# A change to a kernel

A Trainium2 kernel in raw Bass. Each change is traced through the code before it is run; then its result is given, and at the end why.

## The inputs

From the reference program:

~~~python
D_MODEL = 1024
BATCH = 1
SEQ = 256
DEPTH = 1
HEAD_DIM = 64
MOBA_HEADS = 8
NSA_HEADS = 8
NSA_GROUPS = 2
NSA_HPG = NSA_HEADS // NSA_GROUPS
N_HEADS_TOTAL = MOBA_HEADS + NSA_HEADS
MOBA_WIDTH = MOBA_HEADS * HEAD_DIM
NSA_WIDTH = NSA_HEADS * HEAD_DIM
NSA_KV_WIDTH = NSA_GROUPS * HEAD_DIM
MOBA_BLOCK = 256
MOBA_TOPK = 3
CMP_LEN = 32
CMP_STRIDE = 16
CMP_HIDDEN = 256
SEL_BLOCK = 64
SEL_TOPN = 16
WINDOW = 512
NUM_BUCKETS = 32
MAX_DISTANCE = 1024
Q_CHUNK = 64
EPS = 1e-6
NEG = -1e30
BIG = 1e30
SPLIT_SIZES = (MOBA_WIDTH, MOBA_WIDTH, MOBA_WIDTH, MOBA_WIDTH, NSA_WIDTH, NSA_KV_WIDTH, NSA_KV_WIDTH, NSA_KV_WIDTH, NSA_KV_WIDTH, NSA_KV_WIDTH, NSA_KV_WIDTH, 3 * NSA_HEADS, NSA_WIDTH, 2 * D_MODEL)
IN_WIDTH = sum(SPLIT_SIZES)
DEPTH_2 = 2
GRID_W = 64
CTX_LEN = 256
N_Q_HEADS = 8
N_KV_HEADS = 2
ATTN_WIDTH = N_Q_HEADS * HEAD_DIM
KV_WIDTH = 2 * N_KV_HEADS * HEAD_DIM
CONV_CH = D_MODEL - ATTN_WIDTH
CONF_K = 31
ROPE_AXIS_DIM = HEAD_DIM // 2
Q_BLOCK = 128
def setup_inputs(seed=0):
    out = dict(first_inputs(seed))
    for name, value in second_inputs(seed + 1).items():
        if name != "x":
            out[name + "_2"] = value
    for name, value in third_inputs(seed + 2).items():
        if name != "x":
            out[name + "_3"] = value
    return out
def setup_inputs(seed=0):
    import zlib
    import numpy as np
    out = dict(_drawn_inputs(seed))
    spreads = {}
    factors = {'q_norm_a': 2.928,
     'k_norm_a': 3.3,
     'q_norm_b': 4.051,
     'k_norm_cmp': 5.12,
     'k_norm_sel': 4.935,
     'k_norm_win': 4.574,
     'cmp_pos_k': 5.923,
     'cmp_pos_v': 2.68,
     'ev_q_g_2': 8.0,
     'ev_k_g_2': 8.0,
     'ev_ln_b_2': 4.265,
     'mem_norm_3': 8.0,
     'gla_gate_b_3': 3.329,
     'gla_out_norm_3': 13.427,
     'mem_qk_norm_3': 8.0,
     'conv_b_3': 2.91}
    for name, (base, spread) in spreads.items():
        noise = np.random.default_rng([zlib.crc32(name.encode()), seed]).standard_normal(out[name].shape)
        drawn = base * np.exp(spread * noise) if base else spread * noise
        out[name] = jnp.asarray(drawn.astype(out[name].dtype))
    for name, factor in factors.items():
        out[name] = (out[name] * factor).astype(out[name].dtype)
    return out
~~~

## The kernel

This version passes the check below. Parts that the changes do not touch are left out, as marked.

~~~python
from contextlib import ExitStack
import math
import numpy as np
import concourse.bass as bass
from concourse import mybir
F32 = mybir.dt.float32
ALU = mybir.AluOpType
ACT = mybir.ActivationFunctionType
AX = mybir.AxisListType
D = 1024
S = 256
P = 128
HD = 64
EPS = 1e-6
MASKED = 1e30
# ... lines 16 to 20 left out
FF_TILES = FF3 // P
CONF_K = 31
ATT_SCALE = HD ** -0.5
ARENA = 15408
def buckets_causal():
    n = np.arange(S)
    nf = np.maximum(n, 16).astype(np.float32)
# ... lines 28 to 31 left out
    nf = np.maximum(n, 1).astype(np.float32)
# ... lines 33 to 51 left out
    row, col = (t // 64).astype(np.float32), (t % 64).astype(np.float32)
# ... lines 53 to 60 left out
    at, where = 0, {}
# ... lines 62 to 79 left out
CONST, CONST_AT = constants()
# ... lines 81 to 84 left out
ROWS = [
# ... lines 86 to 90 left out
def offsets(table):
    at, out = 0, {}
# ... lines 93 to 96 left out
COL_AT, N_COLS = offsets(COLS)
ROW_AT = [offsets(t) for t in ROWS]
N_ROWS = max(n for _, n in ROW_AT)
WEIGHTS = ["x", "w_in", "cmp_w1_k", "cmp_w1_v", "cmp_w2_k", "cmp_w2_v", "rel_bias", "w_branch_a", "w_branch_b",
           "w_out", "ctx_2", "ada_w_2", "ev_w_in_2", "ev_w_out_2", "sc_w_in_2", "sc_w_out_2", "moe_w_r_2",
# ... lines 102 to 107 stand in the diff
    def signals(self, *names):
        self.n += 1
        for name in names:
            assert name not in self.at, name
            self.at[name] = self.n
        return self.sem, 1
    def after(self, name):
        return self.sem, self.planned[name] if self.planned is not None else 1
    def latest(self):
        return self.sem, self.n
def rows_of(w, k0, k1, c0, c1):
    return w[k0 * P:k1 * P, c0:c1].rearrange("(k p) n -> p k n", p=P)
def weight_chunks(A):
# ... lines 121 to 123 left out
    def whole(name, w, k0, k1, c0, c1):
        chunk(name, k1 - k0, c1 - c0, (0, rows_of(w, k0, k1, c0, c1)))
# ... lines 126 to 154 left out
    sc = A["sc_w_in_2"][0]
    for i in range(8):
        chunk(f"sc{i}", 8, 384, *[(P * j, rows_of(sc, 0, 8, 1024 * j + P * i, 1024 * j + P * i + P)) for j in range(3)])
    for i in range(2):
# ... lines 159 to 173 stand in the diff
def program(nc, A, out, planned):
    planned = planned or {}
    chunks = weight_chunks(A)
# ... lines 177 to 179 left out
    for name in names:
        n, _, _, pieces = chunks[name]
# ... lines 182 to 184 left out
    with ctx:
        def sb(name, shape, dt=F32):
            return ctx.enter_context(nc.sbuf_tensor(name, shape, dt))
        def sem(name):
            return ctx.enter_context(nc.semaphore(name))
        ring = sb("ring", [P, RING, SLOT])
        x = sb("x_sb", [P, 2, D])
        xn = sb("xn", [P, 2, D])
        hT = sb("hT", [P, 8, S])
        const = sb("const", [P, CONST.shape[1]])
        cols = sb("cols", [P, N_COLS])
        rows = sb("rows", [P, N_ROWS])
        arena = sb("arena", [P, ARENA])
        s_buf = sb("s_buf", [P, 2, 512])
        p_buf = sb("p_buf", [P, 2, 512])
        pT_buf = sb("pT_buf", [P, 2, 512])
        row_min = sb("row_min", [P, 64])
        row_sum = sb("row_sum", [P, 64])
        stats = sb("stats", [P, 128])
        small = sb("small", [P, 512])
# ... lines 205 to 207 left out
        bank = [ctx.enter_context(nc.psum_tensor(f"bank{b}", [P, 512], F32)) for b in range(8)]
        def view(at, *shape):
            n = int(np.prod(shape))
            assert at + n <= ARENA, (at, shape)
            v = arena[:, at:at + n]
            if len(shape) == 2:
                return v.rearrange("p (a b) -> p a b", b=shape[1])
            if len(shape) == 3:
                return v.rearrange("p (a b c) -> p a b c", b=shape[1], c=shape[2])
            return v
        def constant(name, p=P):
            at, n = CONST_AT[name]
            return const[0:p, at:at + n]
        def col(name, i=0, n=None):
            at, width = COL_AT[name]
            return cols[:, at + i:at + i + (n or 1)]
        def row(block, name, i=0, n=None, p=P):
            at, width = ROW_AT[block][0][name]
            return rows[0:p, at + i:at + i + (n or width)]
# ... lines 227 to 229 left out
        pe_s, act_s, dve_s, pool_s, sp_s = (Steps(sem(f"{e}_steps"), planned.get(e)) for e in ("pe", "act", "dve", "pool", "sp"))
# ... lines 231 to 234 left out
        scratch = nc.dram_tensor("bias_rows", (2, 16, 512), F32, kind="Internal").ap()
        block = ctx.enter_context(nc.Block())
        ident = constant("ident")
        def slot(name):
            n, kt, width, _ = chunks[name]
# ... lines 240 to 242 left out
        def waits(eng, *marks):
            for steps, name in marks:
                eng.wait_ge(*steps.after(name))
        freed = {}
        def claim(*banks):
            for b in banks:
                for steps, name in freed.pop(b, ()):
# ... lines 250 to 262 stand in the diff
            for t in range(2):
                v.tensor_scalar(dst[:, t, :], src[:, t, :], stats[:, 4 + t:5 + t], None, ALU.mult)\
                    .then_inc(*dve_s.signals(f"{tag}.xn{t}"))
        def head_norm_dve(tag, buf, n_heads, gain, width=HD, scale=None, before=(), scratch_to=None, p=P, tiles=2):
            v = nc.vector
            waits(v, *before)
# ... lines 269 to 294 left out
        def norm_pool(tag):
            rstd_pool(tag, stats[:, 0:2], stats[:, 2:4], stats[:, 4:6], D)
        def head_norm_pool(tag, n_heads, width=HD, p=P, tiles=2):
            rstd_pool(tag, *[stats[0:p, 16 + 24 * i:16 + 24 * i + tiles * n_heads] for i in range(3)], width)
        def turn_pe(tag, items, before=(), tokens=P, tiles=2):
            waits(nc.tensor, *before)
            for i, (src, dst, _, _) in enumerate(items):
                p, b = i // 2, 6 + (i // 2) % 2
                if i % 2 == 0:
                    claim(b)
                for t in range(tiles):
                    n = dst.shape[0]
                    at = 256 * (i % 2) + P * t
                    ins = nc.tensor.transpose(bank[b][0:n, at:at + tokens], src(t), constant("ident", tokens)[:, 0:tokens])
                if i % 2 or i == len(items) - 1:
                    ins.then_inc(*pe_s.signals(f"{tag}.T{p}"))
                    lend(b, ((act_s, dve_s)[p % 2], f"{tag}.e{p}"))
        def turn_evac(tag, items, parity, before=(), tokens=P, tiles=2):
# ... lines 313 to 337 left out
        def turned(tag, items):
            n = (len(items) + 1) // 2
            return [((act_s, dve_s)[p % 2], f"{tag}.e{p}") for p in range(max(0, n - 2), n)]
        def feature_items(src, dst, n, scale=None, shift=None):
            return [(lambda t, k=k: src[:, t, P * k:P * k + P], dst[:, k, :], scale(k) if scale else None,
                     shift(k) if shift else None) for k in range(n)]
        def pair_items(src, dst, n, scale=None):
            return feature_items(src, dst, n, (lambda k: scale) if scale is not None else None)
        def twice_dve(tag, src, dst, heads, before=()):
# ... lines 347 to 356 left out
        def dense_pe(name, lhsT, chunk=None, by=(act_s, dve_s), before=(), c0=0, n=None, last=True, M=P):
# ... lines 358 to 371 left out
        def dense_T_pe(name, rhs, blocks, by=(dve_s, dve_s), before=()):
# ... lines 373 to 385 left out
        def copy_acc(name, dst, tiles, before=()):
            for t in tiles:
                eng, steps = ((nc.scalar, act_s), (nc.vector, dve_s))[t]
                waits(eng, *before)
                eng.wait_ge(*pe_s.after(f"{name}.acc{t}"))
                d = dst(t)
                src = bank[acc_banks(name) + t][:, 0:d.shape[-1]]
                ins = nc.scalar.activation(d, src, ACT.Copy) if t == 0 else nc.vector.tensor_copy(d, src)
                ins.then_inc(*steps.signals(f"{name}.free{t}"))
        def attention_pe(tag, units, before=(), o_banks=4, also=None):
# ... lines 396 to 436 left out
        def attention_act(tag, units, before=(), o_banks=4, also=None):
# ... lines 438 to 460 left out
        def attention_dve(tag, units, before=(), o_banks=4, also=None):
# ... lines 462 to 496 left out
                        v.scalar_tensor_tensor(out=u["dst"], in0=src, scalar=f, in1=u["dst"], op0=ALU.mult, op1=ALU.add)\
                            .then_inc(*dve_s.signals(f"{tag}.o{j}"))
                    else:
                        v.tensor_scalar(u["dst"], src, f, None, ALU.mult).then_inc(*dve_s.signals(f"{tag}.o{j}"))
                if also:
                    also(i)
        def unit(q, k, v, keys, dst, bias=None, valid=None, factor=None, add=False):
# ... lines 504 to 507 left out
        def residual_dve(name, half, gate=None):
            v = nc.vector
            for t in range(2):
                v.wait_ge(*pe_s.after(f"{name}.acc{t}"))
                src = bank[acc_banks(name) + t][:, 0:512]
                dst = x[:, t, 512 * half:512 * half + 512]
                if gate is not None:
                    tmp = s_buf[:, t, :]
                    v.tensor_tensor(tmp, src, gate[:, 512 * half:512 * half + 512], ALU.mult).then_inc(*dve_s.signals(f"{name}.free{t}"))
                    v.wait_ge(*dve_s.latest())
                    v.tensor_tensor(dst, dst, tmp, ALU.add).then_inc(*dve_s.signals(f"{name}.x{t}"))
                else:
                    v.tensor_tensor(dst, dst, src, ALU.add).then_inc(*dve_s.signals(f"{name}.free{t}", f"{name}.x{t}"))
        acc_order = ([f"in{i}" for i in IN_ORDER] + [f"gm{i}" for i in range(4)]
                     + [f"branch_{w}{i}" for w in "ab" for i in range(2)] + ["out1_0", "out1_1"]
# ... lines 523 to 530 stand in the diff
        p1 = view(0, 2, W1)
# ... lines 532 to 534 left out
        kwinT = rows[:, 384:896].rearrange("p (k s) -> p k s", s=S)
# ... lines 536 to 556 left out
        for h in range(8):
            g, lo = h // 4, HD * (h % 2)
            for t in range(2):
                keys = P * (t + 1)
                dst = p1[:, t, QB + HD * h:QB + HD * h + HD]
                gate = [p1[:, t, GB + 3 * h + i:GB + 3 * h + i + 1] for i in range(3)]
# ... lines 563 to 615 left out
        load_n.update(x=16, const=16, cols=16, rows=16, side=16 * 5, bias=32)
# ... lines 617 to 672 left out
            def head_norm(name, c0, heads, piece):
                v.wait_ge(*dve_s.latest())
                v.wait_ge(*act_s.after(f"in{piece}.free0"))
                head_norm_dve(name, p1[:, :, c0:c0 + HD * heads], heads, row(0, name), scratch_to=s_buf)
# ... lines 677 to 770 left out
            def project(i, before=()):
                dense_pe(f"in{i}", lambda k: hT[:, k, :], before=before)
# ... lines 773 to 837 left out
        s_side2 = {n: sem(f"loaded_{n}") for n in ("ctx", "w_r", "rows1", "rows2", "bias3", "mem", "gate_w")}
        def loaded2(eng, name, times=1):
            eng.wait_ge(s_side2[name], 16 * times)
# ... lines 841 to 1294 left out
        def final_norm_dve():
# ... lines 1296 to 1298 left out
            g = row(1, "final_g_2")
            for t in range(2):
                v.tensor_tensor(x[:, t, :], xn[:, t, :], g, ALU.mult).then_inc(*dve_s.signals(f"final.x{t}"))
            v.wait_ge(*dve_s.latest())
# ... lines 1303 to 1316 stand in the diff
        diff_items = pair_items(p3[0][:, :, 0:768], dqT, 6, -ATT_SCALE) + pair_items(p3[0][:, :, 768:1536], dkT, 6)
        mix_items = [feature_items(p3[l][:, :, 0:768], hT, 6) + feature_items(p3[l][:, :, MQ[l]:MQ[l] + 256], hT[:, 6:8], 2) for l in range(2)]
        diff_units = []
        for h in range(6):
            for t in range(2):
                keys = P * (t + 1)
                for m in range(2):
                    diff_units.append(unit(pair(dqT, 2 * h + m, t), pair(dkT, 2 * h + m)[:, 0:keys],
                                           [p3[0][:, k, 1536 + P * h:1536 + P * h + P] for k in range(t + 1)], keys,
                                           p3[0][:, t, P * h:P * h + P], bias=reversed_bias(table3, h, t, keys),
                                           factor=minus_lam if m else None, add=bool(m)))
        mem_units = [[unit(pair(mqT[l], h, t), pair(mkT[l], h), [mkv[l][:, k, 256 + HD * h:256 + HD * h + HD] for k in range(2)], S,
                           p3[l][:, t, MQ[l] + HD * h:MQ[l] + HD * h + HD]) for h in range(4) for t in range(2)] for l in range(2)]
# ... lines 1330 to 1378 stand in the diff
                for h in range(NH3):
# ... lines 1380 to 1386 stand in the diff
                    if i >= 2:
                        t_.wait_ge(*dve_s.after(f"scoreT{i - 2}"))
                    q0 = slice(P * t, P * t + P)
                    t_.matmul(bank[4 + i % 2][:, 0:P], kieT[:, h, q0], qeT[:, h, q0], start=True, stop=True, skip_group_check=True)
                    t_.matmul(bank[4 + i % 2][:, P:2 * P], keT[:, h, q0], qieT[:, h, q0], start=True, stop=True, skip_group_check=True)\
                        .then_inc(*pe_s.signals(f"score{i}"))
                if i >= 1:
# ... lines 1394 to 1400 left out
                    for n in range(max(1, 2 * t), 2 * t + 2):
                        lo = 64 * (n % 2)
                        ins = t_.matmul(out_[lo:lo + 64, 0:DV], qeT[:, h, 64 * n:64 * n + 64], state[n][:, h, :], start=False, stop=True,
                                        skip_group_check=True)
                    ins.then_inc(*pe_s.signals(f"gla pv{j}"))
            for b in range(4):
# ... lines 1407 to 1459 stand in the diff
            for n in (1, 2):
                v.wait_ge(*pe_s.after(f"kv{n}"))
                v.wait_ge(*dve_s.latest())
                for h in range(NH3):
# ... lines 1464 to 1469 stand in the diff
                    v.wait_ge(*pe_s.after(f"score{i}"))
                    if i >= 2:
                        v.wait_ge(*pe_s.after(f"gla pv{i - 2}"))
                    for lo in (0, 64):
                        hi = lo + 64
                        v.tensor_copy(scoreT[i % 2][lo:hi, lo:hi], bank[4 + i % 2][lo:hi, lo:hi]).then_inc(*dve_s.signals())
# ... lines 1476 to 1488 left out
            v.wait_ge(*act_s.after("silu r"))
            v.tensor_tensor(p[:, :, 0:768], p[:, :, 0:768], p[:, :, 1536:2304], ALU.mult).then_inc(*dve_s.signals("mixed1"))
# ... lines 1491 to 1493 left out
        def ffn_pe(l):
            t_ = nc.tensor
            tag = f"hf{l}"
# ... lines 1497 to 1502 stand in the diff
                name = f"down{l}_{c}"
                await_chunk(t_, name)
# ... lines 1505 to 1518 left out
        def ffn_act(l):
# ... lines 1520 to 1523 left out
            for i in range(n + 1):
                if i < n:
                    name = f"up{l}_{i}"
                    if i >= 2:
                        a.wait_ge(*dve_s.after(f"up{l}_{i - 2}.c"))
# ... lines 1529 to 1532 left out
                if i >= 1:
# ... lines 1534 to 1539 stand in the diff
            norm_dve(f"nf{l}", x, xn)
            turn_evac(f"hf{l}", hf_items[l], 1)
            v.wait_ge(*pe_s.after(f"hf{l}.T3"))
            for b in range(2):
                v.memset(up_buf[b][:, :, 0:2], 0.0).then_inc(*dve_s.signals(*([f"up{l}.zero"] if b else [])))
            for i in range(n + 1):
                if i < n:
                    v.wait_ge(*act_s.after(f"up{l}_{i}.free1"))
                    v.wait_ge(*dve_s.latest())
                    for tap in range(3):
                        for j in range(4):
# ... lines 1551 to 1555 left out
                            else:
                                v.wait_ge(dve_s.sem, dve_s.n - 3)
                                ins = v.scalar_tensor_tensor(out=dst, in0=src, scalar=w, in1=dst, op0=ALU.mult, op1=ALU.add)
                            ins.then_inc(*dve_s.signals(*([f"up{l}_{i}.c"] if tap == 2 and j == 3 else [])))
                if i >= 1:
# ... lines 1561 to 1566 stand in the diff
                    dst = x[:, t, 512 * half:512 * half + 512]
                    v.tensor_tensor(dst, dst, bank[2 * half + t][:, :], ALU.add).then_inc(*dve_s.signals(f"down{l}.x{half}{t}"))
# ... lines 1569 to 1682 stand in the diff
                sp.dma_start(slot(name)[:, :, c0:c0 + src.shape[2]], src).then_inc(landed[n % RING], 16)
        def moe_parts(l):
            return [f"moe{l}_{e}{w}" for e in range(N_EXPERTS) for w in ("g0", "g1", "u0", "u1", "d0", "d1")]
# ... lines 1686 to 1703 left out
        def _(sp):
# ... lines 1705 to 1772 left out
        A = {n: nc.dram_tensor(f"in_{n}", a.shape, mybir.dt.from_np(a.dtype), kind="ExternalInput").ap() for n, a in arrays.items()}
        out = nc.dram_tensor("out", (1, S, D), F32, kind="ExternalOutput").ap()
        return nc, program(nc, A, out, planned)
    _, planned = written(None)
    nc, _ = written(planned)
    r = run_bass_kernel_spmd(nc, [{f"in_{n}": a for n, a in arrays.items()}], core_ids=[0])
    return r.results[0]["out"]
~~~

## The check

Each version is built for the chip and then run in the instruction-level simulator with its race detector on. The run must end, and the outputs must be finite and agree with the reference within bounds. A version can fail by a data race, a semaphore race, a deadlock, NaN or inf, wrong values, a read of memory that it has not written, or a refusal by the build. The simulator fills memory that was never written with NaN and refuses most reads of bytes that still belong to an earlier tile. The race detector takes semaphore waits and drains, with what follows from them, as order. Queue order serves between TensorE's matmuls and transposes, except in the row-tile case below; on another engine it does not order a compute instruction's write after an earlier compute instruction's read, whatever the distance. It also counts as data races, when nothing orders them, two engines on one PSUM bank and 32-partition quadrant, reads included; two matmuls from different row tiles of one tiling mode into one bank and quadrant; and two Pool instructions in which different Q7 cores both read or both write the same 16 partitions, the cores being counted from each operand's start partition. A wait on an engine's compute instruction covers its earlier compute instructions. Most reads of SBUF or PSUM bytes last written under another tensor's name are refused, padding included.

## Change 1, to the kernel above

~~~diff
--- before.py
+++ after.py
@@ -102,6 +102,8 @@
            "moe_w_gate_2", "moe_w_up_2", "moe_w_down_2", "mem_3", "rel_bias_3", "w_in_diff_3", "w_in_gla_3",
            "gla_gate_w_3", "w_mem_kv_3", "w_out_3", "w_up_3", "w_down_3"]
 IN_ORDER = (5, 0, 1, 4, 6, 2, 3, 7)
+ORDER3 = ((4, 0, 1, 2, 3), (4, 5, 0, 1, 3, 2))
+MEMKV1_AFTER = 7
 class Steps:
     def __init__(self, sem, planned):
         self.sem, self.planned, self.n, self.at = sem, planned, 0, {}
@@ -159,15 +161,18 @@
         whole(f"sc_out{i}", A["sc_w_out_2"][0], 0, 8, 512 * i, 512 * i + 512)
     moe(1)
     for l, (name, w, width) in enumerate((("diff", "w_in_diff_3", 2560), ("gla", "w_in_gla_3", 2576))):
-        whole(f"memkv{l}", A["w_mem_kv_3"][l], 0, 8, 0, 512)
-        for i in range(-(-width // 512)):
+        for i in ORDER3[l]:
             whole(f"{name}{i}", A[w][0], 0, 8, 512 * i, min(512 * i + 512, width))
+            if (l, i) == (0, 0):
+                whole("memkv0", A["w_mem_kv_3"][0], 0, 8, 0, 512)
         for i in range(2):
             whole(f"out3_{l}_{i}", A["w_out_3"][l], 0, 8, 512 * i, 512 * i + 512)
         up = A["w_up_3"][l]
         for i in range(FF_TILES // 2):
             chunk(f"up{l}_{i}", 8, 512, (0, rows_of(up, 0, 8, 256 * i, 256 * i + 256)),
                   (256, rows_of(up, 0, 8, FF3 + 256 * i, FF3 + 256 * i + 256)))
+            if (l, i) == (0, MEMKV1_AFTER):
+                whole("memkv1", A["w_mem_kv_3"][1], 0, 8, 0, 512)
         for i in range(6):
             whole(f"down{l}_{i}", A["w_down_3"][l], 4 * i, min(4 * i + 4, FF_TILES), 0, 1024)
     return chunks
@@ -250,13 +255,15 @@
                     nc.tensor.wait_ge(*steps.after(name))
         def lend(b, *marks):
             freed[b] = marks
-        def norm_dve(tag, src, dst, before=()):
+        def norm_dve(tag, src, dst, before=(), squares=None):
             waits(nc.vector, *before)
             v = nc.vector
             if dve_s.n:
                 v.wait_ge(*dve_s.latest())
             for t in range(2):
-                v.tensor_tensor_reduce(out=dst[:, t, :], in0=src[:, t, :], in1=src[:, t, :], scale=1.0, scalar=0.0,
+                if squares is not None:
+                    v.wait_ge(*dve_s.latest())
+                v.tensor_tensor_reduce(out=dst[:, t, :] if squares is None else squares, in0=src[:, t, :], in1=src[:, t, :], scale=1.0, scalar=0.0,
                                        op0=ALU.mult, op1=ALU.add, accum_out=stats[:, t:t + 1]).then_inc(*dve_s.signals())
             dve_s.at[f"{tag}.ss"] = dve_s.n
             v.wait_ge(*pool_s.after(f"{tag}.rstd"))
@@ -523,8 +530,11 @@
                      + ["ev_glu0", "ev_glu1", "ev_q", "ev_ctx", "ev_own", "ev_out0", "ev_out1"]
                      + [f"sc{i}" for i in range(8)] + ["sc_out0", "sc_out1"])
         for l, name in enumerate(("diff", "gla")):
-            acc_order += [f"memkv{l}"] + [f"{name}{i}" for i in range((5, 6)[l])] + [f"out3_{l}_{i}" for i in range(2)]
-            acc_order += [f"up{l}_{i}" for i in range(FF_TILES // 2)]
+            for i in ORDER3[l]:
+                acc_order += [f"{name}{i}"] + (["memkv0"] if (l, i) == (0, 0) else [])
+            acc_order += [f"out3_{l}_{i}" for i in range(2)]
+            for i in range(FF_TILES // 2):
+                acc_order += [f"up{l}_{i}"] + (["memkv1"] if (l, i) == (0, MEMKV1_AFTER) else [])
         flat_xn = xn[:, :, :].rearrange("p t n -> p (t n)")
         QA, KA, VA, ZA, QB, KC, KSEL, VSEL, KWIN, VWIN, GB, ZB, W1 = (
             0, 512, 1024, 1536, 2048, 2560, 2816, 2944, 3072, 3200, 3328, 3352, 3864)
@@ -1303,14 +1313,16 @@
         WIDTH3 = (2560, 2576)
         MQ = (2304, 2320)
         p3 = [view(0, 2, w) for w in WIDTH3]
-        mem_raw = [view(10496, 2, D), view(9504, 2, D)]
+        mem_raw = [view(10496, 2, D), view(9760, 2, D)]
+        hmT = [view(7424, 8, S), view(12832, 8, S)]
+        s_flat = s_buf[:, :, :].rearrange("p a b -> p (a b)")
         mkv = [view(12544, 2, 512), view(11808, 2, 512)]
-        mqT = [view(13568, 2, S), view(7200, 2, S)]
-        mkT = [view(14080, 2, S), view(7712, 2, S)]
+        mqT = [view(13568, 2, S), view(12832, 2, S)]
+        mkT = [view(14080, 2, S), view(13344, 2, S)]
         table3 = view(5120, 6, 384)
         dqT, dkT = view(7424, 6, S), view(8960, 6, S)
         minus_lam = stats[:, 124:125]
-        hm_items = [feature_items(xn, hT, 8, scale=lambda k, l=l: col("mem_norm_3", 8 * l + k)) for l in range(2)]
+        hm_items = [feature_items(mem_raw[l], hmT[l], 8, scale=lambda k, l=l: col("mem_norm_3", 8 * l + k)) for l in range(2)]
         ha_items = [feature_items(xn, hT, 8, scale=lambda k, l=l: col("attn_norm_3", 8 * l + k)) for l in range(2)]
         hf_items = [feature_items(xn, hT, 8, scale=lambda k, l=l: col("ffn_norm_3", 8 * l + k)) for l in range(2)]
         mem_items = [pair_items(p3[l][:, :, MQ[l]:MQ[l] + 256], mqT[l], 2, -ATT_SCALE) + pair_items(mkv[l][:, :, 0:256], mkT[l], 2) for l in range(2)]
@@ -1330,49 +1342,51 @@
         DK, DV, NH3 = 96, 192, 4
         K_SCALE = DK ** -0.5
         TAU = 16.0
-        log_a, softplus = view(5152, 2, 384), view(5920, 2, 384)
-        gate_w = arena[0:16, 6688:7072]
-        eg, ieg, gdiff = view(7200, 2, 384), view(7968, 2, 384), view(8736, 2, 384)
-        qe, kie, kdec = view(9504, 2, 384), view(10272, 2, 384), view(11040, 2, 384)
+        log_a, eg, ieg, qe, kie, kdec = (view(5152 + 768 * i, 2, 384) for i in range(6))
+        softplus, gdiff = p_buf[:, :, 0:384], s_buf[:, :, 0:384]
+        gate_w = small[0:16, 0:384]
         def heads_T(at):
             return view(at, NH3, S)[0:DK]
-        qeT, kieT, qieT, keT = (heads_T(at) for at in (11808, 12832, 5152, 6176))
+        qeT, kieT = heads_T(9760), heads_T(10784)
+        qieT, keT = hT[0:DK, 0:NH3, :], hT[0:DK, NH3:2 * NH3, :]
         state = [None, flat_xn[0:DK, 0:768].rearrange("p (h v) -> p h v", v=DV),
                  flat_xn[0:DK, 768:1536].rearrange("p (h v) -> p h v", v=DV), view(13856, NH3, DV)[0:DK]]
         decay = arena[0:DK, 14624:14640]
         scoreT = [view(14640 + P * i, P) for i in range(2)]
-        glT = arena[0:16, 14896:15152]
+        glT = pT_buf[0:16, 0, 0:S]
         gl_items = [(lambda t: p3[1][:, t, 2304:2320], glT, None, None)]
         past_items = ([(lambda t, h=h: qe[:, t, DK * h:DK * h + DK], qeT[:, h, :], None, None) for h in range(NH3)]
                       + [(lambda t, h=h: kie[:, t, DK * h:DK * h + DK], kieT[:, h, :], None, None) for h in range(NH3)])
         future_items = ([(lambda t, h=h: ieg[:, t, DK * h:DK * h + DK], qieT[:, h, :], None, None) for h in range(NH3)]
                         + [(lambda t, h=h: eg[:, t, DK * h:DK * h + DK], keT[:, h, :], None, None) for h in range(NH3)])
-        def gla_pe():
+        def gla_z_pe():
             t_ = nc.tensor
-            turn_pe("gl", gl_items)
             waits(t_, *turned("gl", gl_items))
             loaded2(t_, "gate_w")
             claim(4, 5)
             for t in range(2):
                 ins = t_.matmul(bank[4 + t][:, 0:384], glT[:, P * t:P * t + P], gate_w, start=True, stop=True)
             ins.then_inc(*pe_s.signals("gate z"))
+        def gla_sums_pe():
+            t_ = nc.tensor
             t_.wait_ge(*dve_s.after("log a"))
-            claim(0, 6, 7)
+            claim(6, 7)
             for t in range(2):
                 t_.matmul(bank[4 + t][:, 0:384], constant("cumsum"), log_a[:, t, :], start=True, stop=True)
-                t_.matmul(bank[6 + t][:, 0:384], constant("chunksum"), log_a[:, t, :], start=True, stop=True)
+                t_.matmul(bank[6 + t][:, 0:384], constant("chunksum"), log_a[:, t, :], start=True, stop=True, skip_group_check=True)
+            for t in range(2):
                 for h in range(NH3):
-                    ins = t_.matmul(bank[0][0:DK, 4 * h + 2 * t:4 * h + 2 * t + 2], log_a[:, t, DK * h:DK * h + DK],
+                    at = 384 + 4 * h + 2 * t
+                    ins = t_.matmul(bank[6][0:DK, at:at + 2], log_a[:, t, DK * h:DK * h + DK],
                                     constant("chunksum")[:, 0:65:64], start=True, stop=True, skip_group_check=True)
             ins.then_inc(*pe_s.signals("gla sums"))
-            lend(6, (act_s, "gla ends"))
+            lend(6, (act_s, "gla decay"))
             lend(7, (act_s, "gla ends"))
-            lend(0, (act_s, "gla decay"))
             lend(4, (act_s, "gla decay"), (dve_s, "gdiff"))
             lend(5, (act_s, "gla decay"), (dve_s, "gdiff"))
-            turn_pe("past", past_items, before=[(dve_s, "kie")])
-            turn_pe("future", future_items, before=[(dve_s, "ke")])
-            t_.wait_ge(*dve_s.after("kdec"))
+        def gla_states_pe():
+            t_ = nc.tensor
+            waits(t_, (dve_s, "kdec"), (dve_s, "gla2.free1"), (act_s, "gla2.free0"))
             claim(0, 1, 2, 3, 4, 5)
             for n in range(3):
                 t, lo = n // 2, 64 * (n % 2)
@@ -1380,7 +1394,12 @@
                     ins = t_.matmul(bank[2 * n + h // 2][0:DK, DV * (h % 2):DV * (h % 2) + DV], kdec[lo:lo + 64, t, DK * h:DK * h + DK],
                                     p3[1][lo:lo + 64, t, 768 + DV * h:768 + DV * h + DV], start=True, stop=True, skip_group_check=True)
                 ins.then_inc(*pe_s.signals(f"kv{n}"))
-            waits(t_, *turned("past", past_items), *turned("future", future_items), (dve_s, "state3"))
+            for b in range(6):
+                lend(b, (dve_s, "state3"))
+        def gla_pe():
+            t_ = nc.tensor
+            claim(0, 1, 2, 3, 4, 5)
+            waits(t_, *turned("past", past_items), *turned("future", future_items))
             for i in range(2 * NH3 + 1):
                 if i < 2 * NH3:
                     t, h = i // NH3, i % NH3
@@ -1407,53 +1426,50 @@
                 lend(b, (dve_s, "gla o7"))
             lend(4, (dve_s, "scoreT7"))
             lend(5, (dve_s, "scoreT7"))
-        def gla_act():
+        def gla_gate_act():
             a = nc.scalar
-            r = p3[1][:, :, 1536:2304]
-            a.wait_ge(*dve_s.after("gla5.free1"))
-            a.activation(r, r, ACT.Silu).then_inc(*act_s.signals("silu r"))
-            turn_evac("gl", gl_items, 0)
             a.wait_ge(*dve_s.after("gla z"))
             for func, scale, bias in ((ACT.Abs, 1.0, 0.0), (ACT.Exp, -1.0, 0.0), (ACT.Ln, 1.0, 1.0)):
                 src = log_a if func == ACT.Abs else softplus
                 a.activation(softplus, src, func, scale=scale, bias=bias).then_inc(*act_s.signals(*(["softplus"] if func == ACT.Ln else [])))
                 a.wait_ge(*act_s.latest())
+        def gla_decay_act():
+            a = nc.scalar
             a.wait_ge(*pe_s.after("gla sums"))
             for t in range(2):
                 a.activation(gdiff[:, t, :], bank[6 + t][:, 0:384], ACT.Copy).then_inc(*act_s.signals(*(["gla ends"] if t else [])))
             for t in range(2):
                 a.activation(eg[:, t, :], bank[4 + t][:, 0:384], ACT.Exp, scale=1 / TAU).then_inc(*act_s.signals())
                 a.activation(ieg[:, t, :], bank[4 + t][:, 0:384], ACT.Exp, scale=-1 / TAU).then_inc(*act_s.signals())
-            a.activation(decay, bank[0][0:DK, 0:16], ACT.Exp, scale=1 / TAU).then_inc(*act_s.signals("gla decay"))
+            a.activation(decay, bank[6][0:DK, 384:400], ACT.Exp, scale=1 / TAU).then_inc(*act_s.signals("gla decay"))
             a.wait_ge(*dve_s.after("gdiff"))
             a.activation(gdiff, gdiff, ACT.Exp, scale=1 / TAU).then_inc(*act_s.signals("gla to end"))
-            turn_evac("past", past_items, 0)
-            turn_evac("future", future_items, 0)
-        def gla_dve():
+        def gla_gate_dve():
+            v = nc.vector
+            v.wait_ge(*pe_s.after("gate z"))
+            for t in range(2):
+                v.tensor_tensor(log_a[:, t, :], bank[4 + t][:, 0:384], row(2, "gla_gate_b_3"), ALU.add).then_inc(*dve_s.signals(*(["gla z"] if t else [])))
+            v.wait_ge(*act_s.after("softplus"))
+            v.wait_ge(*dve_s.latest())
+            v.scalar_tensor_tensor(out=log_a, in0=log_a, scalar=0.0, in1=softplus, op0=ALU.min, op1=ALU.subtract).then_inc(*dve_s.signals("log a"))
+        def gla_decay_dve():
             v = nc.vector
             p = p3[1]
-            turn_evac("gl", gl_items, 1)
-            v.wait_ge(*pe_s.after("gate z"))
-            for t in range(2):
-                v.tensor_tensor(log_a[:, t, :], bank[4 + t][:, 0:384], row(2, "gla_gate_b_3"), ALU.add).then_inc(*dve_s.signals(*(["gla z"] if t else [])))
-            v.wait_ge(*act_s.after("softplus"))
-            v.wait_ge(*dve_s.latest())
-            v.scalar_tensor_tensor(out=log_a, in0=log_a, scalar=0.0, in1=softplus, op0=ALU.min, op1=ALU.subtract).then_inc(*dve_s.signals("log a"))
-            for s_ in scoreT:
-                v.memset(s_, 0.0).then_inc(*dve_s.signals())
             v.wait_ge(*act_s.after("gla decay"))
             for t in range(2):
                 v.tensor_tensor(gdiff[:, t, :], gdiff[:, t, :], bank[4 + t][:, 0:384], ALU.subtract).then_inc(*dve_s.signals(*(["gdiff"] if t else [])))
             q, k = p[:, :, 0:384], p[:, :, 384:768]
+            waits(v, (act_s, "gla1.free0"))
+            v.wait_ge(*dve_s.latest())
             v.scalar_tensor_tensor(out=qe, in0=q, scalar=K_SCALE, in1=eg, op0=ALU.mult, op1=ALU.mult).then_inc(*dve_s.signals("qe"))
             v.tensor_tensor(kie, k, ieg, ALU.mult).then_inc(*dve_s.signals("kie"))
             v.wait_ge(*dve_s.latest())
             v.scalar_tensor_tensor(out=ieg, in0=q, scalar=K_SCALE, in1=ieg, op0=ALU.mult, op1=ALU.mult).then_inc(*dve_s.signals("qie"))
             v.tensor_tensor(eg, k, eg, ALU.mult).then_inc(*dve_s.signals("ke"))
-            turn_evac("past", past_items, 1)
-            turn_evac("future", future_items, 1)
             v.wait_ge(*act_s.after("gla to end"))
             v.tensor_tensor(kdec, k, gdiff, ALU.mult).then_inc(*dve_s.signals("kdec"))
+        def gla_states_dve():
+            v = nc.vector
             v.wait_ge(*pe_s.after("kv0"))
             for i in range(2):
                 v.tensor_copy(state[1][:, 2 * i:2 * i + 2, :], bank[i][0:DK, 0:2 * DV].rearrange("p (h v) -> p h v", v=DV)).then_inc(*dve_s.signals())
@@ -1464,6 +1480,12 @@
                     v.scalar_tensor_tensor(out=state[n + 1][:, h, :], in0=state[n][:, h, :], scalar=decay[:, 4 * h + n:4 * h + n + 1],
                                            in1=bank[2 * n + h // 2][0:DK, DV * (h % 2):DV * (h % 2) + DV], op0=ALU.mult, op1=ALU.add)\
                         .then_inc(*dve_s.signals(*([f"state{n + 1}"] if h == NH3 - 1 else [])))
+        def gla_dve():
+            v = nc.vector
+            p = p3[1]
+            for s_ in scoreT:
+                v.memset(s_, 0.0).then_inc(*dve_s.signals())
+            v.wait_ge(*dve_s.latest())
             later = constant("later").bitcast(mybir.dt.int32)
             for i in range(2 * NH3 + 1):
                 if i < 2 * NH3:
@@ -1497,6 +1519,10 @@
             turn_pe(tag, hf_items[l], before=[(dve_s, f"nf{l}.xn1")])
             for i in range(FF_TILES // 2):
                 dense_T_pe(f"up{l}_{i}", hT, 4, by=(act_s, act_s), before=turned(tag, hf_items[l]) if i == 0 else ())
+                if (l, i) == (0, MEMKV1_AFTER - 1):
+                    turn_pe("hm1", hm_items[1], before=[(dve_s, "nm1.xn1")])
+                if (l, i) == (0, MEMKV1_AFTER):
+                    dense_pe("memkv1", lambda k: hmT[1][:, k, :], before=turned("hm1", hm_items[1]))
             t_.wait_ge(*dve_s.after(f"up{l}_{FF_TILES // 2 - 1}.h"))
             claim(0, 1, 2, 3)
             for c in range(6):
@@ -1534,6 +1560,10 @@
                     a.wait_ge(*dve_s.after(f"up{l}_{i - 1}.c"))
                     c = conv_buf[(i - 1) % 2][:, 2:4, :]
                     a.activation(c, c, ACT.Silu).then_inc(*act_s.signals(f"up{l}_{i - 1}.s"))
+                if (l, i) == (0, MEMKV1_AFTER - 1):
+                    turn_evac("hm1", hm_items[1], 0)
+                if (l, i) == (0, MEMKV1_AFTER):
+                    copy_acc("memkv1", lambda t: mkv[1][:, t, :], [0])
         def ffn_dve(l):
             v = nc.vector
             n = FF_TILES // 2
@@ -1561,6 +1591,15 @@
                     c = conv_buf[(i - 1) % 2]
                     v.wait_ge(*act_s.after(f"up{l}_{i - 1}.s"))
                     v.tensor_tensor(actT[:, 2 * i - 2:2 * i, :], c[:, 0:2, :], c[:, 2:4, :], ALU.mult).then_inc(*dve_s.signals(f"up{l}_{i - 1}.h"))
+                if (l, i) == (0, MEMKV1_AFTER - 3):
+                    loaded2(v, "mem", 2)
+                    norm_dve("nm1", mem_raw[1], mem_raw[1], squares=s_flat)
+                if (l, i) == (0, MEMKV1_AFTER - 1):
+                    turn_evac("hm1", hm_items[1], 1)
+                if (l, i) == (0, MEMKV1_AFTER):
+                    copy_acc("memkv1", lambda t: mkv[1][:, t, :], [1])
+                    v.wait_ge(*dve_s.latest())
+                    head_norm_dve("mem k1", mkv[1][:, :, 0:256], 4, row(2, "mem_qk_norm_3", 128 + 64, 64), before=[(act_s, "memkv1.free0"), (pe_s, "hf0.T3")])
             for half in range(2):
                 for t in range(2):
                     v.wait_ge(*pe_s.after(f"down{l}.{half}{t}"))
@@ -1569,114 +1608,170 @@
         name3 = (("diff", 5), ("gla", 6))
         def third_pool():
             g = nc.gpsimd
-            for l in range(2):
-                g.wait_ge(*dve_s.after(("final.x1", "down0.x11")[l]))
-                g.dma_start(mem_raw[l], A["mem_3"][0].rearrange("(t p) d -> p t d", p=P)).then_inc(s_side2["mem"], 16)
-                if l == 0:
-                    g.dma_start(rows[:, 0:ROW_AT[2][1]], A["rows2"].partition_broadcast(P)).then_inc(s_side2["rows2"], 16)
-                    g.dma_start(table3, bass.AP(scratch.tensor, 16 * 512, [[1, P], [512, 6], [1, 384]])).then_inc(s_side2["bias3"], 16)
-                else:
-                    g.dma_start(gate_w, A["gla_gate_w_3"][0]).then_inc(s_side2["gate_w"], 16)
-                norm_pool(f"nm{l}")
-                norm_pool(f"na{l}")
-                head_norm_pool(f"mem k{l}", 4)
-                head_norm_pool(f"mem q{l}", 4)
-                if l == 0:
-                    head_norm_pool("diff q", 12)
-                    head_norm_pool("diff k", 12)
-                    head_norm_pool("diff norm", 6, width=P)
-                else:
-                    head_norm_pool("gla norm", NH3, width=DV)
-                norm_pool(f"nf{l}")
+            g.wait_ge(*dve_s.after("final.x1"))
+            g.dma_start(mem_raw[0], A["mem_3"][0].rearrange("(t p) d -> p t d", p=P)).then_inc(s_side2["mem"], 16)
+            g.dma_start(rows[:, 0:ROW_AT[2][1]], A["rows2"].partition_broadcast(P)).then_inc(s_side2["rows2"], 16)
+            g.dma_start(table3, bass.AP(scratch.tensor, 16 * 512, [[1, P], [512, 6], [1, 384]])).then_inc(s_side2["bias3"], 16)
+            g.dma_start(gate_w, A["gla_gate_w_3"][0]).then_inc(s_side2["gate_w"], 16)
+            norm_pool("na0")
+            norm_pool("nm0")
+            head_norm_pool("mem q0", 4)
+            head_norm_pool("mem k0", 4)
+            head_norm_pool("diff q", 12)
+            head_norm_pool("diff k", 12)
+            head_norm_pool("diff norm", 6, width=P)
+            g.wait_ge(*dve_s.after("diff norm"))
+            g.dma_start(mem_raw[1], A["mem_3"][0].rearrange("(t p) d -> p t d", p=P)).then_inc(s_side2["mem"], 16)
+            norm_pool("nf0")
+            norm_pool("nm1")
+            head_norm_pool("mem k1", 4)
+            norm_pool("na1")
+            head_norm_pool("mem q1", 4)
+            head_norm_pool("gla norm", NH3, width=DV)
+            norm_pool("nf1")
+        def piece3(l, i, tile):
+            copy_acc(f"{name3[l][0]}{i}", lambda t: p3[l][:, t, 512 * i:min(512 * i + 512, WIDTH3[l])], [tile])
         def third_act():
             a = nc.scalar
-            for l in range(2):
-                turn_evac(f"hm{l}", hm_items[l], 0)
-                copy_acc(f"memkv{l}", lambda t: mkv[l][:, t, :], [0])
-                turn_evac(f"ha{l}", ha_items[l], 0)
-                kind, n = name3[l]
-                for i in range(n):
-                    copy_acc(f"{kind}{i}", lambda t: p3[l][:, t, 512 * i:min(512 * i + 512, WIDTH3[l])], [0])
-                if l == 0:
-                    a.wait_ge(*dve_s.after("lam sums"))
-                    a.activation(stats[:, 122:124], stats[:, 120:122], ACT.Exp).then_inc(*act_s.signals("lam exps"))
-                turn_evac(f"mq{l}", mem_items[l], 0)
-                if l == 0:
-                    turn_evac("dq", diff_items, 0)
-                    attention_act("diff", diff_units)
-                attention_act(f"mem{l}", mem_units[l])
-                if l == 1:
-                    gla_act()
-                turn_evac(f"mix{l}", mix_items[l], 0)
-                ffn_act(l)
+            turn_evac("ha0", ha_items[0], 0)
+            piece3(0, 4, 0)
+            turn_evac("hm0", hm_items[0], 0)
+            piece3(0, 0, 0)
+            copy_acc("memkv0", lambda t: mkv[0][:, t, :], [0])
+            piece3(0, 1, 0)
+            piece3(0, 2, 0)
+            turn_evac("mq0", mem_items[0], 0)
+            piece3(0, 3, 0)
+            a.wait_ge(*dve_s.after("lam sums"))
+            a.activation(stats[:, 122:124], stats[:, 120:122], ACT.Exp).then_inc(*act_s.signals("lam exps"))
+            turn_evac("dq", diff_items, 0)
+            attention_act("diff", diff_units)
+            attention_act("mem0", mem_units[0])
+            turn_evac("mix0", mix_items[0], 0)
+            ffn_act(0)
+            turn_evac("ha1", ha_items[1], 0)
+            piece3(1, 4, 0)
+            piece3(1, 5, 0)
+            turn_evac("gl", gl_items, 0)
+            piece3(1, 0, 0)
+            turn_evac("mq1", mem_items[1], 0)
+            gla_gate_act()
+            piece3(1, 1, 0)
+            gla_decay_act()
+            piece3(1, 3, 0)
+            r = p3[1][:, :, 1536:2304]
+            waits(a, (dve_s, "gla3.free1"), (act_s, "gla3.free0"))
+            a.activation(r, r, ACT.Silu).then_inc(*act_s.signals("silu r"))
+            turn_evac("past", past_items, 0)
+            piece3(1, 2, 0)
+            turn_evac("future", future_items, 0)
+            attention_act("mem1", mem_units[1])
+            turn_evac("mix1", mix_items[1], 0)
+            ffn_act(1)
         def third_dve():
             v = nc.vector
-            for l in range(2):
-                loaded2(v, "mem", l + 1)
-                norm_dve(f"nm{l}", mem_raw[l], xn)
-                turn_evac(f"hm{l}", hm_items[l], 1)
-                copy_acc(f"memkv{l}", lambda t: mkv[l][:, t, :], [1])
-                norm_dve(f"na{l}", x, xn, before=[(pe_s, f"hm{l}.T3")])
-                turn_evac(f"ha{l}", ha_items[l], 1)
-                kind, n = name3[l]
-                for i in range(n):
-                    copy_acc(f"{kind}{i}", lambda t: p3[l][:, t, 512 * i:min(512 * i + 512, WIDTH3[l])], [1])
+            norm_dve("na0", x, xn)
+            turn_evac("ha0", ha_items[0], 1)
+            loaded2(v, "mem")
+            norm_dve("nm0", mem_raw[0], mem_raw[0], squares=s_flat)
+            piece3(0, 4, 1)
+            turn_evac("hm0", hm_items[0], 1)
+            loaded2(v, "rows2")
+            def head_norm(tag, buf, heads, gain, *before, **how):
                 v.wait_ge(*dve_s.latest())
-                waits(v, (act_s, f"{kind}{n - 1}.free0"))
-                loaded2(v, "rows2")
-                head_norm_dve(f"mem k{l}", mkv[l][:, :, 0:256], 4, row(2, "mem_qk_norm_3", 128 * l + 64, 64))
-                v.wait_ge(*dve_s.latest())
-                head_norm_dve(f"mem q{l}", p3[l][:, :, MQ[l]:MQ[l] + 256], 4, row(2, "mem_qk_norm_3", 128 * l, 64))
-                v.wait_ge(*dve_s.latest())
-                if l == 0:
-                    for i in range(2):
-                        lv = [row(2, "diff_lambda_3", 64 * (2 * i + j), 64) for j in range(2)]
-                        v.tensor_tensor_reduce(out=s_buf[:, i, 0:64], in0=lv[0], in1=lv[1], scale=1.0, scalar=0.0, op0=ALU.mult, op1=ALU.add,
-                                               accum_out=stats[:, 120 + i:121 + i]).then_inc(*dve_s.signals(*(["lam sums"] if i else [])))
-                    head_norm_dve("diff q", p3[0][:, :, 0:768], 12, row(2, "diff_qk_norm_3", 0, 64))
-                    v.wait_ge(*dve_s.latest())
-                    head_norm_dve("diff k", p3[0][:, :, 768:1536], 12, row(2, "diff_qk_norm_3", 64, 64))
-                    loaded2(v, "bias3")
-                    v.memset(table3[0:64, :, 128:192], MASKED).then_inc(*dve_s.signals())
-                    v.wait_ge(*act_s.after("lam exps"))
-                    v.scalar_tensor_tensor(out=minus_lam, in0=stats[:, 123:124], scalar=-0.2, in1=stats[:, 122:123], op0=ALU.add, op1=ALU.subtract)\
-                        .then_inc(*dve_s.signals())
-                    v.wait_ge(*dve_s.latest())
-                turn_evac(f"mq{l}", mem_items[l], 1)
-                if l == 0:
-                    turn_evac("dq", diff_items, 1)
-                    attention_dve("diff", diff_units)
-                    v.wait_ge(*dve_s.latest())
-                attention_dve(f"mem{l}", mem_units[l])
-                v.wait_ge(*dve_s.latest())
-                if l == 0:
-                    head_norm_dve("diff norm", p3[0][:, :, 0:768], 6, row(2, "diff_out_norm_3"), width=P, scale=0.8)
-                else:
-                    gla_dve()
-                turn_evac(f"mix{l}", mix_items[l], 1)
-                residual_dve(f"out3_{l}_0", 0)
-                residual_dve(f"out3_{l}_1", 1)
-                ffn_dve(l)
+                head_norm_dve(tag, buf, heads, gain, before=[(act_s, b) for b in before], **how)
+            v.wait_ge(*pe_s.after("hm0.T3"))
+            head_norm("mem q0", p3[0][:, :, MQ[0]:MQ[0] + 256], 4, row(2, "mem_qk_norm_3", 0, 64), "diff4.free0")
+            piece3(0, 0, 1)
+            copy_acc("memkv0", lambda t: mkv[0][:, t, :], [1])
+            head_norm("mem k0", mkv[0][:, :, 0:256], 4, row(2, "mem_qk_norm_3", 64, 64), "memkv0.free0")
+            piece3(0, 1, 1)
+            head_norm("diff q", p3[0][:, :, 0:768], 12, row(2, "diff_qk_norm_3", 0, 64), "diff1.free0")
+            for i in range(2):
+                lv = [row(2, "diff_lambda_3", 64 * (2 * i + j), 64) for j in range(2)]
+                v.tensor_tensor_reduce(out=s_buf[:, i, 0:64], in0=lv[0], in1=lv[1], scale=1.0, scalar=0.0, op0=ALU.mult, op1=ALU.add,
+                                       accum_out=stats[:, 120 + i:121 + i]).then_inc(*dve_s.signals(*(["lam sums"] if i else [])))
+            piece3(0, 2, 1)
+            head_norm("diff k", p3[0][:, :, 768:1536], 12, row(2, "diff_qk_norm_3", 64, 64), "diff2.free0")
+            turn_evac("mq0", mem_items[0], 1)
+            loaded2(v, "bias3")
+            v.memset(table3[0:64, :, 128:192], MASKED).then_inc(*dve_s.signals())
+            piece3(0, 3, 1)
+            v.wait_ge(*act_s.after("lam exps"))
+            v.scalar_tensor_tensor(out=minus_lam, in0=stats[:, 123:124], scalar=-0.2, in1=stats[:, 122:123], op0=ALU.add, op1=ALU.subtract)\
+                .then_inc(*dve_s.signals())
+            turn_evac("dq", diff_items, 1)
+            v.wait_ge(*dve_s.latest())
+            v.wait_ge(*act_s.after("diff3.free0"))
+            attention_dve("diff", diff_units)
+            attention_dve("mem0", mem_units[0])
+            head_norm("diff norm", p3[0][:, :, 0:768], 6, row(2, "diff_out_norm_3"), width=P, scale=0.8)
+            turn_evac("mix0", mix_items[0], 1)
+            residual_dve("out3_0_0", 0)
+            residual_dve("out3_0_1", 1)
+            ffn_dve(0)
+            norm_dve("na1", x, xn)
+            turn_evac("ha1", ha_items[1], 1)
+            piece3(1, 4, 1)
+            piece3(1, 5, 1)
+            turn_evac("gl", gl_items, 1)
+            head_norm("mem q1", p3[1][:, :, MQ[1]:MQ[1] + 256], 4, row(2, "mem_qk_norm_3", 128, 64), "gla5.free0")
+            piece3(1, 0, 1)
+            turn_evac("mq1", mem_items[1], 1)
+            gla_gate_dve()
+            piece3(1, 1, 1)
+            gla_decay_dve()
+            piece3(1, 3, 1)
+            turn_evac("past", past_items, 1)
+            piece3(1, 2, 1)
+            turn_evac("future", future_items, 1)
+            gla_states_dve()
+            attention_dve("mem1", mem_units[1])
+            gla_dve()
+            turn_evac("mix1", mix_items[1], 1)
+            residual_dve("out3_1_0", 0)
+            residual_dve("out3_1_1", 1)
+            ffn_dve(1)
         def third_pe():
-            for l in range(2):
-                whole_h = lambda k: hT[:, k, :]
-                turn_pe(f"hm{l}", hm_items[l], before=[(dve_s, f"nm{l}.xn1")])
-                dense_pe(f"memkv{l}", whole_h, before=turned(f"hm{l}", hm_items[l]))
-                turn_pe(f"ha{l}", ha_items[l], before=[(dve_s, f"na{l}.xn1")])
-                kind, n = name3[l]
-                for i in range(n):
-                    dense_pe(f"{kind}{i}", whole_h, before=turned(f"ha{l}", ha_items[l]) if i == 0 else ())
-                turn_pe(f"mq{l}", mem_items[l], before=[(dve_s, f"mem q{l}")])
-                if l == 0:
-                    turn_pe("dq", diff_items, before=[(dve_s, "diff k")])
-                    attention_pe("diff", diff_units, before=turned("dq", diff_items))
-                attention_pe(f"mem{l}", mem_units[l], before=turned(f"mq{l}", mem_items[l]))
-                if l == 1:
-                    gla_pe()
-                turn_pe(f"mix{l}", mix_items[l], before=[(dve_s, ("diff norm", "mixed1")[l])])
+            def project(l, i, before=()):
+                dense_pe(f"{name3[l][0]}{i}", lambda k: hT[:, k, :], before=before)
+            def out3(l):
                 for i in range(2):
-                    dense_pe(f"out3_{l}_{i}", whole_h, by=(dve_s, dve_s), before=turned(f"mix{l}", mix_items[l]))
-                ffn_pe(l)
+                    dense_pe(f"out3_{l}_{i}", lambda k: hT[:, k, :], by=(dve_s, dve_s), before=turned(f"mix{l}", mix_items[l]))
+            turn_pe("ha0", ha_items[0], before=[(dve_s, "na0.xn1")])
+            project(0, 4, turned("ha0", ha_items[0]))
+            turn_pe("hm0", hm_items[0], before=[(dve_s, "nm0.xn1")])
+            project(0, 0)
+            dense_pe("memkv0", lambda k: hmT[0][:, k, :], before=turned("hm0", hm_items[0]))
+            project(0, 1)
+            project(0, 2)
+            turn_pe("mq0", mem_items[0], before=[(dve_s, "mem k0")])
+            project(0, 3)
+            turn_pe("dq", diff_items, before=[(dve_s, "diff k")])
+            attention_pe("diff", diff_units, before=turned("dq", diff_items) + [(act_s, "diff3.free0")])
+            attention_pe("mem0", mem_units[0], before=turned("mq0", mem_items[0]))
+            turn_pe("mix0", mix_items[0], before=[(dve_s, "diff norm")])
+            out3(0)
+            ffn_pe(0)
+            turn_pe("ha1", ha_items[1], before=[(dve_s, "na1.xn1")])
+            project(1, 4, turned("ha1", ha_items[1]))
+            project(1, 5)
+            turn_pe("gl", gl_items, before=[(act_s, "gla4.free0"), (dve_s, "gla4.free1")])
+            project(1, 0)
+            turn_pe("mq1", mem_items[1], before=[(dve_s, "mem q1")])
+            gla_z_pe()
+            project(1, 1)
+            gla_sums_pe()
+            project(1, 3)
+            turn_pe("past", past_items, before=[(dve_s, "kie")])
+            project(1, 2)
+            turn_pe("future", future_items, before=[(dve_s, "ke")])
+            gla_states_pe()
+            attention_pe("mem1", mem_units[1], before=turned("mq1", mem_items[1]))
+            gla_pe()
+            turn_pe("mix1", mix_items[1], before=[(dve_s, "mixed1")])
+            out3(1)
+            ffn_pe(1)
         def load_plain(sp, name):
             n, kt, width, pieces = chunks[name]
             for c0, src in pieces:
~~~

### Trace

**Step 1, the hunks in order.**
- ORDER3 and MEMKV1_AFTER are new.
- `weight_chunks` and `acc_order` move memkv0 behind diff0 and memkv1 behind up0_7, and reorder the diff/gla pieces.
- `norm_dve` gains `squares`.
- Views: mem_raw[1], hmT, mqT/mkT[1], the six gla views, softplus (p_buf), gdiff (s_buf), gate_w (small), qieT/keT (hT) and glT (pT_buf).
- gla_pe/act/dve are split. The chunk ends move from bank 0 to bank 6, columns 384:400.
- The FFN of layer 0 gains nm1, hm1, memkv1 and mem k1.
- third_pool/act/dve/pe are unrolled and interleaved.

**Step 2, weight order.** Does PE consume chunks in ring order?
- Layer 0 loads 4, 0, memkv0, 1, 2, 3. third_pe runs diff4, diff0, memkv0, diff1, diff2, diff3.
- Layer 1 loads 4, 5, 0, 1, 3, 2, and PE projects the same.
- memkv1 follows up0_7 in chunks, in acc_order and in ffn_pe.

The three lists agree.

**Step 3, arena.**
- mem_raw[0] is 10496–12544, hmT[0] 7424–9472, mkv[0] 12544–13568, mqT[0] to 14080, mkT[0] to 14592.
- mem_raw[1] is 9760–11808, mkv[1] to 12832, hmT[1] 12832–14880.
- The six gla views run 5152 + 6·768 = 9760. qeT ends at 10784 and kieT at 11808. mqT[1]/mkT[1] cover 12832–13856, state 3 ends at 14624, decay at 14640, scoreT at 14896, below 15408.

hmT[0] shares bytes with dqT/dkT, which are written only after `dq.T…`; on PE those transposes follow memkv0's matmuls. mem_raw[1] lies over dkT and mem_raw[0], and its DMA sits behind `g.wait_ge(*dve_s.after("diff norm"))`, after the attention's outputs. mqT[1] covers hmT[1], which memkv1 has finished reading when mq1 transposes.

The FFN's actT, up_buf and conv_buf are in left-out lines, so whether they stay below 9760 cannot be read here.

**Step 4, nm0 and nm1 in place.** The sum of squares reads mem_raw and writes s_flat. The second trip waits `dve_s.latest()` before rewriting s_flat. The scaling overwrites mem_raw only after `{tag}.rstd`, which needs Pool to have seen `.ss`. The stats columns are reused by nm0 after na0, and the opening wait on latest covers na0's reads. Pool's order (na0, nm0, mem q0, mem k0, diff q, diff k, diff norm, nf0, nm1, mem k1, na1, mem q1, gla norm, nf1) equals DVE's.

The "mem" semaphore: DVE waits 16, and the second DMA issues only after "diff norm", later on DVE, so 16 has one source.

**Step 5, layer 0 reads.**
- mem q0 uses columns 2304–2560, all in piece 4 (2048–2560), and waits diff4.free0.
- diff q (0–768) needs pieces 0 and 1; it waits diff1.free0, with ACT's earlier copies included.
- diff k waits diff2.free0.
- V (1536–2304) needs pieces 3 and 4: PE waits diff3.free0, and DVE's half precedes dq.e5, which `turned` returns (12 items, p = 4, 5).

The wait between `attention_dve("diff")` and mem0 is gone. The mem0 units have no bias, and diff's final outputs depend on its PE results, hence on the older exps. The inner lines are left out; nothing printed shows adjacent DVE accesses to the same bytes.

**Step 6, FFN insertion, i = 4, 6, 7.** DVE does nm1 after i=4. PE issues hm1 after up0_6. ACT takes p=0, 2 and DVE p=1, 3 at the end of i=6. PE's up0_7 needs no later event. memkv1 waits on hm1.e2 and e3, and both engines copy it at i=7. ACT's silu at i=7 needs up6.c, which DVE gives during i=6 before its hm1 evacuation. No cycle. mem k1 waits memkv1.free0 and hf0.T3.

**Step 7, gla columns.**
- gl reads 2304–2320 after both gla4 frees.
- mem q1 (2320–2576) waits gla5.free0.
- q and k (0–768) wait gla1.free0 plus latest.
- V (768–1536) waits both gla2 frees.
- r (1536–2304) waits both gla3 frees.

All pieces are covered.

**Step 8, PSUM.** Banks 4 and 5 hold gate z without a lend while `project(1, 1)` runs. Could gla1 land there? `acc_banks` is left out. Its base indexes two banks, so a rotation over 0–3 never reaches 4. The length of acc_order depends on the hidden FF_TILES. With 22 tiles gla1 has index 58, and a rotation over three pairs gives banks 2 and 3. No conflict shows.

The sums overwrite banks 4 and 5 after "log a", which follows DVE's reads of z. Bank 6 takes columns 0–384 and then 384–400, each with start=True. As the Trainium skill's PSUM page says, first_mm clears bits and not data, and nothing accumulates later, so the first columns survive. Bank 6 is lent until "gla decay", ACT's last read of it, and bank 7 until "gla ends".

**Step 9, borrowed buffers.**
- softplus in p_buf: ACT writes after "gla z", so PE is past mem0; mem1's ACT writes come after gla sums, hence after DVE's "log a" read.
- gdiff in s_buf: ACT's write follows gla sums and so DVE's earlier scratch.
- qieT/keT in hT are written after future.T, behind `project(1, 2)` on PE. That closes the worst-looking overwrite.
- glT in pT_buf is read by gate z before mem1.
- gate_w in small: DMA after final.x1, and PE waits `loaded2(t_, "gate_w")`. Other uses of small are not printed.

**Step 10, states and mem1 between.** gla_states lends banks 0–5 on state3. mem1 or gla_pe must claim them, so PE passes state3 before it reads the states. state[1] and state[2] in xn are written after kv0, long after the ha1 transposes. The scoreT memset is followed by a wait on latest.

**Step 11, deadlock.** z → gla z → softplus → log a → sums → decay → gdiff → exp → kdec. PE's projections between these need only earlier frees. ACT copies gla1 before decay, and PE issues gla1 before sums. past needs kie, then evacuations that both engines reach after piece 3. silu r waits gla3.free1, which DVE gives before past. No loop is found.

**Step 12, weighing.** No fault follows from the printed lines. The riskiest new access is the early load of mem_raw[1] with hmT[1] during FFN 0, closed against attention by the wait on "diff norm" and against the FFN buffers only by unseen addresses; small is the other unseen place. The forecast is a pass.

Verdict before the run: it passes the check (chance of passing: 79 in 100).

### Result

The version passed the check.

## Why change 1 passed

A near version failed with a data race:

~~~text
RaceCondition: Single-core race (core 0)
READ(arena) without proper synchronization with prior op WRITE(arena) which is DVE instruction #1418, but this READ is only synchronized with DVE instructions through #1417.
Prior Instruction I-4614 : DVE TensorCopy wait:S[pe_steps]>=637 out=[dt.float32@arena_set+3088:[[15408, 128], [1, 512]]] in=[dt.float32@bank1_set:[[512, 128], [1, 512]]]  update:S[dve_steps]++1
Current Instruction I-4620 : DVE TensorTensor out=[dt.float32@arena_set+8224:[[15408, 128], [1, 768]]] in=[dt.float32@arena_set+384:[[15408, 128], [2576, 2], [1, 384]], dt.float32@arena_set+6688:[[15408, 128], [1, 768]]] op=AluOpType.mult  update:S[dve_steps]++1
~~~

From that version to this one:

~~~diff
--- before.py
+++ after.py
@@ -1461,4 +1461,5 @@
             q, k = p[:, :, 0:384], p[:, :, 384:768]
             waits(v, (act_s, "gla1.free0"))
+            v.wait_ge(*dve_s.latest())
             v.scalar_tensor_tensor(out=qe, in0=q, scalar=K_SCALE, in1=eg, op0=ALU.mult, op1=ALU.mult).then_inc(*dve_s.signals("qe"))
             v.tensor_tensor(kie, k, ieg, ALU.mult).then_inc(*dve_s.signals("kie"))
~~~

The weakest place is `gla_decay_dve`, now run directly after `piece3(1, 1, 1)`. That copy writes columns 512 to 1024 of `p3[1]` for token tile 1, at arena offset 2576 + 512 = 3088, the output of I-4614. `kie` reads `k`, columns 384 to 768 of both tiles, so tile 1 shares columns 512 to 768 with it. I-4620 is that multiplication: its inputs start at 384 and at 6688 (`ieg`), its output at 8224 (`kie`).

The other waits stop one instruction short. `gla_sums_pe` waits for "log a", the DVE instruction just before the copy, so "gla decay" proves DVE only through #1417, while the copy is #1418. `gla1.free0` concerns ACT's tile. The added `v.wait_ge(*dve_s.latest())` covers the copy.

The rule is the check's, shown in the message: DVE queue order does not order the read after the write. The VectorE page also asks for a semaphore on a same-engine read-after-write, yet says one intervening DVE op removed the stale read it measured. Here the `gdiff` and `qe` operations intervene, so harm on a chip is not run. In the kernel before the change, `third_dve` waited `dve_s.latest()` after all pieces.

The trace in hindsight. The forecast was right. Step 7 decided it: "q and k (0–768) wait gla1.free0 plus latest" names the very wait whose absence raced, though without saying why `latest` is needed.

Step 8 is false in "gives banks 2 and 3": I-4614 reads `bank1_set` for tile 1 of gla1, so the pair is banks 0 and 1. Its finding that banks 4 and 5 are untouched stands.

Step 3 on the FFN buffer addresses, step 5 on the inner attention lines, and step 9 on other uses of `small` rested on left-out lines. The pass settles these for the simulator's check.

To carry over. When an engine's copies are interleaved with the arithmetic that reads them, check that each read stands behind a wait or an explicit drain that covers that engine's own last copy: a wait routed through another engine may prove only the instruction before it.
